# A change to a kernel

A Trainium2 kernel in Tile. Each change is traced through the code before it is run; then its result is given, and at the end why.

## The inputs

From the reference program:

~~~python
D_MODEL = 1024
BATCH = 1
SEQ = 256
DEPTH = 2
GRID_W = 64
CTX_LEN = 256
HEAD_DIM = 64
ATTN_WIDTH = D_MODEL // 2
N_HEADS = ATTN_WIDTH // HEAD_DIM
KV_HEADS = N_HEADS // 4
Q_PER_KV = N_HEADS // KV_HEADS
KV_WIDTH = KV_HEADS * HEAD_DIM
WINDOW = 128
ATTN_BLOCK = WINDOW
ATTN_SCALE = HEAD_DIM ** -0.5
ROPE_BASE = 10000.0
ROPE_PAIRS = HEAD_DIM // 4
SSM_WIDTH = D_MODEL // 4
SSM_GROUP = 16
SSM_GROUPS = SSM_WIDTH // SSM_GROUP
SSM_STATE = 64
LOG_DT_MIN = math.log(1e-3)
LOG_DT_MAX = math.log(1e-1)
CONV_WIDTH = D_MODEL // 4
CONV_K = 3
MIX_WIDTH = ATTN_WIDTH + SSM_WIDTH + CONV_WIDTH
Q_END = ATTN_WIDTH
K_END = Q_END + KV_WIDTH
V_END = K_END + KV_WIDTH
U_END = V_END + SSM_WIDTH
GB_END = U_END + CONV_WIDTH
GC_END = GB_END + CONV_WIDTH
IN_COLS = GC_END + CONV_WIDTH
SPLITS = (Q_END, K_END, V_END, U_END, GB_END, GC_END)
D_FF = ((8 * D_MODEL // 3 + 127) // 128) * 128
MACARON = 0.5
N_MOD = 9
EPS = 1e-6
NEG_INF = -1e30
~~~

The reference program's inputs, by name, type and shape:

~~~text
x: float32 [1, 256, 1024]
c: float32 [1, 1024]
ctx: float32 [1, 256, 1024]
c_ctx: float32 [1024]
w_ada: float32 [2, 1024, 9216]
b_ada: float32 [2, 9216]
norm_pre: float32 [2, 3, 1024]
norm_post: float32 [2, 3, 1024]
ffn_w_gate: float32 [2, 2, 1024, 2816]
ffn_w_up: float32 [2, 2, 1024, 2816]
ffn_w_down: float32 [2, 2, 2816, 1024]
w_in: float32 [2, 1024, 1792]
w_out: float32 [2, 1024, 1024]
attn_sink: float32 [2, 8]
ssm_lambda_re: float32 [2, 2, 16, 64]
ssm_lambda_im: float32 [2, 2, 16, 64]
ssm_log_step: float32 [2, 2, 16]
ssm_b_re: float32 [2, 2, 16, 64, 16]
ssm_b_im: float32 [2, 2, 16, 64, 16]
ssm_c_re: float32 [2, 2, 16, 16, 64]
ssm_c_im: float32 [2, 2, 16, 16, 64]
ssm_d: float32 [2, 256]
ssm_w_glu: float32 [2, 256, 256]
ssm_b_glu: float32 [2, 256]
conv_w: float32 [2, 3, 256]
~~~

## The kernel

This version passes the check below. Parts that the changes do not touch are left out, as marked.

~~~python
import math
from contextlib import ExitStack, contextmanager
import concourse.bass as bass
import concourse.tile as tile
from concourse import mybir
from concourse._compat import with_exitstack
F32 = mybir.dt.float32
F32R = mybir.dt.float32r
BF16 = mybir.dt.bfloat16
I32 = mybir.dt.int32
AF = mybir.ActivationFunctionType
OP = mybir.AluOpType
AX = mybir.AxisListType
PSUM = bass.MemoryType.PSUM
ENG = mybir.EngineType
NOSYNC = mybir.DependencyInfo(mybir.DependencyClass.NoSync, mybir.DependencyReason.DATA)
DRAM = bass.MemoryType.DRAM
D = 1024
KD = 8
NF = 22
NL = 2
SEQ = 256
CTX = 256
T = 512
EPS = 1e-6
SCALE = 64 ** -0.5
CH = 8
FGROUPS = (tuple(range(0, 5)), tuple(range(5, 10)), tuple(range(10, 15)), tuple(range(15, 22)))
RF = -27.0 / 1024
MAGIC_ROUND = 12582912.0
RAW = 4
WB = 6
FIRST = 3
SKEW_IN = 4
SLOTS = 39
ORDERED = (ENG.DVE, ENG.Activation, ENG.Pool, ENG.SP)
PO = (0, 1)
PI = (0, 1)
IP = ((), ())
KPAIRS = ((4, 5), (0, 1), (2, 6), (7, 3))
LP = (0, 1)
LT = 4
QSPLIT = (True, False)
PROG = (
    "q1 t10 u t10 U v t8 s0 t12 t8 t9 q0 q3 t11 k t12 s1 S2 w2 t9 t13 t11 t13 o0 S0 S5 T2 b0 q2 o1 V2 T5 w1 S1 b1 "
    "T0 w0 V5 S8 V0 T1 S11 e000 e050 e040 S3 T8 e210 e250 e100 e150 e140 V1 e110 e010 V8 w3 g S4 T11 e220 e120 e260 "
    "e060 e020 e340 e320 e160 e360 e270 e070 e170 w4 T3 V11 w5 T4 e370 e350 e300 e200 e130 e030 y10 e400 e240 y00 "
    "e330 S6 e310 e440 e470 e430 e410 e420 e450 V3 y30 e460 S7 e230 e550 y20 e500 T6 w7 e570 w6 e510 y40 e630 e660 "
    "e750 e540 e520 S10 e720 e740 e650 T7 e560 e760 e770 e700 S9 V6 e640 e730 e620 V4 e741 e610 e600 e771 e711 T9 "
    "e710 e670 e530 e611 y50 e751 V7 T10 e721 e361 y60 e621 e541 e701 y70 e651 e761 x0 z W1 V10 V9 e551 e601 e671 z "
    "e571 e631 e521 e731 e511 e561 e461 e661 e371 e641 e421 e201 y61 e241 W0 e341 e411 e531 e441 e301 e221 e431 "
    "e401 e451 e311 e471 e501 e331 z e131 e321 e121 e351 e251 e271 y71 e231 e261 e001 e211 y41 y51 z e161 e011 e151 "
    "e101 y31 e171 y21 e111 e141 y11 e021 e051 e071 e031 e041 e061 y01 x1",
    "t10 t8 S0 u t10 U S1 s0 r r t9 r r t8 r t12 v t12 t9 T0 S3 s1 S2 t11 T1 t11 V0 t13 t13 r r S4 r o0 S5 T2 S6 V1 "
    "o1 b0 r T4 V2 T3 V4 r b1 T5 S7 V5 r V3 T6 e001 e105 r e104 e011 e004 e100 r T7 e005 e002 e014 e101 e000 e012 g "
    "V7 r V6 e016 e006 e013 e017 e007 e015 e003 e107 e010 x0 e115 e102 e103 e114 e106 e112 e111 e117 e116 e113 e110 "
    "x1",
)
QP = ()
LPF = 4
TORD = (ENG.Activation, ENG.DVE)
UD = ((1, 0),)
UP = (1, 3, 5, 7)
KORD = (0, 4, 1, 5, 2, 6, 3, 7)
DTA = (5.1, 7.0, 6.64)
YB = (2.2, 2.9, 12.6)
YP = (45.0, 8.0, 4.12, 5.43, 8.37, 8.88, 12.75)
YS = ((6.42, 1.34, 4.28, 18.82, 6.31, 3.09, 0.29, 3.43, 7.65), (6.0, 2.0, 4.0, 16.0, 16.0, 4.0, 2.0, 4.0, 8.0))
YA = (1.0, 5.0, 0.1)
ND = 3
NDL = 2
FD = 1
class Trunk:
    def __init__(self, ctx, tc, a, out):
        self.tc, self.nc, self.a, self.out = tc, tc.nc, a, out
        self.n = 0
        self.streams = []
        self.pause = False
        P = lambda name, bufs, **k: ctx.enter_context(tc.tile_pool(name=name, bufs=bufs, **k))
        self.const = P("const", 1)
        self.slots = P("slots", SLOTS)
        self.small = P("small", 2)
        self.wpool = P("w", WB)
        self.mm = P("mm", 6, space=PSUM)
        self.ms = P("ms", 2, space=PSUM)
        self.dram = P("dram", 1, space=DRAM)
    def nm(self, s):
        self.n += 1
        return f"{s}_{self.n}"
    def slot(self, s="s", dt=F32, shape=(128, 512)):
        return self.slots.tile(list(shape), dt, name=self.nm(s), tag="s")
    def ps(self, s="p"):
        return self.mm.tile([128, 512], F32, name=self.nm(s), tag="mm")
    def pm(self, s="m"):
        return self.ms.tile([128, 512], F32, name=self.nm(s), tag="ms")
    def cst(self, name, shape, dt=F32):
        return self.const.tile(list(shape), dt, name=name)
    def tiny(self, s, w, dt=F32):
        return self.small.tile([128, w], dt, name=self.nm(s), tag=f"t_{s}_{w}_{dt}")
    def carve(self, s, w, dt=F32):
        if not self.scratch:
            t = self.slot("scr")
            self.scratch = [t[:, i * w:(i + 1) * w] for i in range(512 // w)]
        t = self.scratch.pop()
        return t if dt == F32 else t.bitcast(dt)
    def wraw(self, src, cols=1024):
        w = self.wpool.tile([128, 1024], F32, name=self.nm("wr"), tag="wr", bufs=RAW)
        self.nc.sync.dma_start(w[:, :cols], src)
        return w
    def wsplit(self, src, cols=1024, pool=False):
        nc = self.nc
        w = self.wraw(src, cols)
        h = self.wpool.tile([128, 1024], F32R, name=self.nm("wh"), tag="wh")
        nc.scalar.activation(h[:, :cols], w[:, :cols], AF.Copy)
        lo = self.wpool.tile([128, 1024], F32R, name=self.nm("wl"), tag="wl")
        eng = nc.gpsimd if pool else nc.vector
        eng.tensor_tensor(lo[:, :cols], w[:, :cols], h.bitcast(F32)[:, :cols], op=OP.subtract)
        return h, lo
    def split(self, x, lo, hi, pool=False):
        nc = self.nc
        xh = self.slot("xh", F32R)
        nc.scalar.activation(xh[:, lo:hi], x[:, lo:hi], AF.Copy)
        xl = self.slot("xl", F32R)
        (nc.gpsimd if pool else nc.vector).tensor_tensor(xl[:, lo:hi], x[:, lo:hi], xh.bitcast(F32)[:, lo:hi], op=OP.subtract)
        return xh, xl
    def mm3(self, p, w, acts, lo, hi, ks=None, start=True, stop=True, o=None):
        nc = self.nc
        o = lo if o is None else o
        po = p[:, o:o + hi - lo]
        wh, wl = w
        last = len(acts) - 1
        for i, (xh, xl) in enumerate(acts):
            k = ks[i] if ks else i
            c = slice(k * 128, k * 128 + 128)
            mm = lambda a_, x_, st, sp: nc.tensor.matmul(po, a_[:, c], x_[:, lo:hi], start=st, stop=sp,
                                                         skip_group_check=True)
            mm(wh, xh, start and i == 0, False)
            mm(wh, xl, False, False)
            mm(wl, xh, False, stop and i == last)
            self.tick(3 * (hi - lo) / 2370)
    def side(self, *gens, low=False):
        q = [list(gens), 0.0, 0.0, low]
        self.streams.append(q)
        return q
    def advance(self, q):
        while q[0]:
            try:
                q[2] = next(q[0][0])
                q[1] = 0.0
                return
            except StopIteration:
                q[0].pop(0)
        if q in self.streams:
            self.streams.remove(q)
    def tick(self, dt):
        for q in list(self.streams):
            if self.pause and q[3]:
                continue
            q[1] += dt
            if q[1] >= q[2]:
                self.advance(q)
    def drain(self, q):
        while q[0]:
            self.advance(q)
# ... lines 165 to 212 left out
    def conditioning(self):
        for s in range(2):
            self.nc.sync.dma_start(self.sb[:, s], self.a["cvec"][s:s + 1, :].to_broadcast([128, D]))
            self.nc.scalar.activation(self.sb[:, s], self.sb[:, s], AF.Silu)
    def ada_dot(self, w, l, m, b, s):
        self.nc.vector.scalar_tensor_tensor(self.junk, w, 1.0, self.sb[:, s], op0=OP.mult, op1=OP.mult,
                                            accum_out=self.mod[l][:, m, b, s:s + 1])
    def ada_end(self, l, m, bs, src=None):
# ... lines 221 to 223 left out
        mod = self.mod[l][:, m, bs]
        col = lambda x: x[:, bs, None].to_broadcast([128, n, 2])
        o = self.gs[l][s_][:, bs] if m % 3 == 1 else mod
        mod = mod if src is None else src
# ... lines 228 to 238 left out
    def ada(self, l, m, dt):
        first = 1 if l == NL - 1 and m >= 5 else 0
        if first:
            self.nc.gpsimd.memset(self.mod[l][:, m], 0.0)
        for b in range(KD):
            w = self.wraw(self.a["w_ada"][l, m, b])
            for s in range(first, 2):
                self.ada_dot(w, l, m, b, s)
            yield dt
        self.ada_end(l, m, slice(0, KD))
        yield 0.1
    def rstd_bcast(self, parts, lo, hi):
        nc = self.nc
        nb = (hi - lo) // 128
        p = parts if not isinstance(parts, tuple) else self.colsum(None, parts[0], lo, hi, True, False)
        if isinstance(parts, tuple):
            self.colsum(p, parts[1], lo, hi, False, True)
        v = self.tiny("v", 4)[:, :nb]
        nc.vector.tensor_scalar(v, p[:, :nb], 1.0 / (D * RF), EPS, op0=OP.mult, op1=OP.add)
# ... lines 258 to 294 left out
        return rb, (p[:, :256], p[:, 256:], rb[:, 256:])
    def colsum(self, p, t, lo, hi, first, last):
        p = p or self.pm("ss")
        for b in range((hi - lo) // 128):
            self.nc.tensor.matmul(p[:, b:b + 1], t[:, lo + b * 128:lo + (b + 1) * 128], self.rf[:, 0:1],
                                  start=first and b == 0, stop=last, skip_group_check=True)
        return p
    def square_acc(self, acc, src, n, lo, hi, last, sq):
        nc = self.nc
        if n == 0:
            nc.scalar.activation(acc[:, lo:hi], src[:, lo:hi], AF.Square)
        elif n == KD - 1:
            nc.scalar.activation(last[:, lo:hi], src[:, lo:hi], AF.Square)
        else:
            nc.scalar.activation(sq, src[:, lo:hi], AF.Square)
            nc.vector.tensor_tensor(acc[:, lo:hi], acc[:, lo:hi], sq, op=OP.add)
# ... lines 311 to 327 left out
    def newH(self):
        return [(self.slot("hh", F32R), self.slot("hl", F32R)) for _ in range(KD)]
# ... lines 330 to 361 left out
    def rows(self):
        nc = self.nc
        l = NL - 1
        for i in range(2):
            p = self.pm("pr")
            nc.tensor.matmul(p[:KD, :128], self.pv[l][i + 1][:, :, 1], self.ident, start=True, stop=True)
            t = self.slots.tile([128, 512], F32, name=self.nm("bt"), tag="bt", bufs=2)[:KD, :128]
            nc.scalar.activation(t, p[:KD, :128], AF.Copy)
            dr = self.dram.tile([KD, 128], F32, name=self.nm("pvr"))
# ... lines 371 to 390 left out
    def tail(self, t, y, i, U=None):
# ... lines 392 to 430 left out
    def mmr(self, p, act, w, t, o, start, stop):
        c = slice(CTX + t * 128, CTX + t * 128 + 128)
        (xh, xl), (wh, wl) = act, w
        mm = lambda x_, a_, st, sp: self.nc.tensor.matmul(p, x_[:, c], a_[:, o:o + 512], start=st, stop=sp,
                                                          skip_group_check=True)
        mm(xh, wh, start, False)
        mm(xl, wh, False, False)
        mm(xh, wl, False, stop)
    def ffn_last(self, U, pend):
        nc, a = self.nc, self.a
# ... lines 441 to 443 left out
        def glu(f, p):
            G[f] = self.slot("xh", F32R), self.slot("xl", F32R)
            gh, gl = G[f]
            g = self.slot("g")[:, lo:]
            u = p[:, 256:]
            nc.scalar.activation(g, p[:, :256], AF.Silu)
            nc.vector.tensor_tensor(u, g, u, op=OP.mult)
            nc.scalar.activation(gh[:, lo:], u, AF.Copy)
            nc.vector.tensor_tensor(gl[:, lo:], u, gh.bitcast(F32)[:, lo:], op=OP.subtract)
        def weights(f):
            return [self.wsplit(a["wgu"][l, 1, i, f], pool=i in LP or f < LPF) for i in range(2)]
        def down(f, t, h):
            if not y:
                y.extend([self.ps("yr") for _ in range(2)] for _ in range(2))
            if f not in wd:
                wd[f] = self.wsplit(a["wdr"][f], pool=2 in LP)
            self.mmr(y[t][h], G[f], wd[f], t, h * 512, f == 0, f == NF - 1)
        W = []
        for f in range(2):
            for i, tag in enumerate(("wh", "wl")):
                w = self.wpool.tile([128, 1024], F32, name=self.nm("wf"), tag=tag)
# ... lines 465 to 480 left out
        H = self.newH()
# ... lines 482 to 503 left out
    def skewed(self, units, H, pend, done):
        W = {}
        for i, (span, q) in enumerate(pend):
            self.drain(q)
            lo, hi, s = span
            use = [n for n, u in enumerate(units) if s in u[1]]
            have = list(W)[-(WB // 2):] if i else []
            use = [n for n in have[::-1] if n in use] + [n for n in use if n not in have]
            first = use[:2]
            for n in first:
                if n not in have:
                    W[n] = units[n][0]()
            ps = [self.ps("sk") for _ in first]
            for k in range(KD):
# ... lines 518 to 522 left out
            for n in use[2:]:
                if n not in have:
                    W[n] = units[n][0]()
                p = self.ps("sk")
                for h, w in enumerate(W[n]):
                    self.mm3(p, w, H, lo, hi, None, h == 0, True, h * 256)
                done(n, p, span)
    def ffn(self, l, j, H, pend, nxt, order=None):
# ... lines 531 to 534 left out
        for gi, fs in enumerate(FGROUPS):
            G = {}
            def glu(f, pg, pu, lo, hi, late=False):
                if f not in G:
                    G[f] = self.slot("xh", F32R), self.slot("xl", F32R)
                gh, gl = G[f]
                g = (self.own("tbb1") if late else self.slot("g"))[:, lo:hi]
                nc.scalar.activation(g, pg, AF.Silu)
                nc.vector.tensor_tensor(pu, g, pu, op=OP.mult)
                nc.scalar.activation(gh[:, lo:hi], pu, AF.Copy)
                nc.vector.tensor_tensor(gl[:, lo:hi], pu, gh.bitcast(F32)[:, lo:hi], op=OP.subtract)
            def weights(f, pool=True):
                return [self.wsplit(a["wgu"][l, j, i, f], pool=pool and i in PI) for i in range(2)]
            def gate_up(f, ws, lo, hi, late=False):
                ps = [self.ps("pgu") for _ in range(2)]
                for p, w in zip(ps, ws):
                    self.mm3(p, w, H, lo, hi)
                glu(f, ps[0][:, lo:hi], ps[1][:, lo:hi], lo, hi, late)
            rest = fs
            if gi == 0 and not isinstance(pend, list):
                rest = fs[FIRST:]
                new = lambda s: self.wpool.tile([128, 1024], F32R, name=self.nm(s), tag=s)
# ... lines 557 to 567 left out
            elif gi == 0:
                rest = fs[SKEW_IN:]
                units = [(lambda f=f: weights(f), (0, 1)) for f in fs[:SKEW_IN]]
                self.skewed(units, H, pend, lambda n, p, span: glu(fs[n], p[:, :256], p[:, 256:], *span[:2]))
            if gi == 0:
                self.pause = False
            for f in rest:
                ws = weights(f, gi == 0 and f != fs[FIRST] * FD)
# ... lines 576 to 582 left out
            def evac(d, lo, hi, c=0):
                if gi == 0:
                    nc.scalar.activation(y[d][:, lo:hi], pd[d][:, lo:hi], AF.Copy)
                else:
                    nc.vector.tensor_tensor(y[d][:, lo:hi], y[d][:, lo:hi], pd[d][:, lo:hi], op=OP.add)
                if lastg:
                    self.square_acc(yacc, y[d], c, lo, hi, ysq, pd[d][:, lo:hi])
            def down(d):
                return self.wsplit(a["wd"][2 * l + j, d, :, fs[0] * 128:(fs[-1] + 1) * 128], n * 128,
                                   pool=lastg and d % 2 in PO)
            def downs(ds, lo, hi):
                for ks in (range(n - 1), range(n - 1, n)):
                    for d in ds:
                        if not ks.start:
                            if d not in wd:
                                wd[d] = down(d)
                            pd[d] = self.ps("pd")
                        self.mm3(pd[d], wd[d], acts[ks.start:ks.stop], lo, hi, ks, ks.start == 0, ks.stop == n)
            if not lastg:
                downs(range(ND), 0, T)
# ... lines 603 to 607 left out
            H2 = self.newH()
            yacc, ysq = (self.own("tvv", 2) for _ in range(2))
            for q in [q for q in self.streams if q[3]]:
                self.drain(q)
# ... lines 612 to 629 left out
    def own(self, tag, bufs=1):
        return self.slots.tile([128, 512], F32, name=self.nm(tag), tag=tag, bufs=bufs)
# ... lines 632 to 654 left out
    def ssm_params(self):
# ... lines 656 to 679 left out
        pw = self.wpool.tile([128, 1024], F32, name=self.nm("pw"), tag="wr", bufs=RAW)[:, :2 * 9 * w]
# ... lines 681 to 722 left out
        self.pw = [self.dram.tile([128, 512], F32, name=self.nm("pw")) for _ in range(2)]
# ... lines 724 to 728 left out
        for _ in range(2):
            v.tensor_tensor(self.m8, self.m8, self.m8, op=OP.mult)
        u8 = self.un
        for _ in range(3):
# ... lines 733 to 742 left out
        def like(x):
            if len(x.shape) == 3:
                return x.rearrange("p (a b) -> p a b", a=orr.shape[1])
            return x
# ... lines 747 to 753 left out
    def ssm_tables(self, l):
        nc, a, g = self.nc, self.a, self.nc.gpsimd
        dr = lambda s, n=1024: self.dram.tile([128, n], F32, name=self.nm(s))
        tb = self.own
        for gh in range(2):
            self.M[l, gh] = dr("M")
# ... lines 760 to 803 left out
        zd = self.dram.tile([256, 240], F32, name=self.nm("Z"))
        for gq in range(4):
            gs = slice(4 * gq, 4 * gq + 4)
            ws = slice(4 * gq, 4 * gq + 4)
            VV = []
# ... lines 809 to 893 left out
    def ssm_chunks1(self, u):
        nc = self.nc
        ut = []
        for half in range(2):
            t = self.wpool.tile([128, 1024], F32, name=self.nm("ut"), tag="wr", bufs=RAW)
# ... lines 899 to 911 left out
    def ssm_chunks2(self, ut):
        nc = self.nc
        U = []
# ... lines 915 to 927 left out
    def ssm_states(self, l, gh, U):
        nc = self.nc
        v = nc.vector
        E, pe = [], []
        for ri in range(2):
            w = self.wraw(self.W[l, gh, ri])
            p = self.ps("pe")
            for i in range(8):
                for d in range(2):
                    hf = slice(64 * d, 64 * d + 64)
                    nc.tensor.matmul(p[hf, i * 64:(i + 1) * 64], w[:, i * 128 + 64 * d:i * 128 + 64 * d + 64],
                                     U[8 * gh + i][:, 64 * d:64 * d + 64], start=True, stop=True,
                                     skip_group_check=True, tile_position=(0, 64 * d))
            e = self.own("tx", 2)
            nc.scalar.activation(e, p, AF.Copy)
            E.append(e)
            pe.append(p)
        R = []
        for i in range(3):
            r = self.own("tvv", 2) if i < 2 else self.own("tt")
            nc.sync.dma_start(r, self.R[l, gh, i])
            R.append(r)
        co, si, rho = R
        tt = [self.own("tw"), self.own("tz")]
        X = [self.own("tc"), self.own("tpw")]
        for i in range(2):
            nc.gpsimd.tensor_tensor(tt[i], E[1 - i], si, op=OP.mult)
        for i, o in enumerate((OP.add, OP.subtract)):
            v.tensor_tensor(pe[i], pe[i], co, op=OP.mult)
            v.tensor_tensor(X[i], pe[i], tt[i], op=o)
        Y = [self.own(f"tbb{i}") for i in range(2)]
        for i in range(2):
            v.tensor_tensor_scan(Y[i], rho, X[i], 0.0, op0=OP.mult, op1=OP.add)
        S = [self.slot("S") for _ in range(2)]
        z = lambda x: x.rearrange("p (g c) -> p g c", c=64)
        f, r = slice(0, 64), slice(64, 128)
        for i, o, tags in ((1, OP.add, ("tw", "tz")), (0, OP.subtract, ("tc", "tpw"))):
            tt = [self.own(t) for t in tags]
            nc.gpsimd.tensor_tensor(tt[1], Y[1 - i], si, op=OP.mult)
            v.tensor_tensor(tt[0], Y[i], co, op=OP.mult)
            s, t0, t1 = z(S[i]), z(tt[0]), z(tt[1])
            v.memset(s[f, :, 0:1], 0.0)
            v.memset(s[r, :, 31:32], 0.0)
            v.tensor_tensor(s[f, :, 1:64], t0[f, :, 0:63], t1[f, :, 0:63], op=o)
            v.tensor_tensor(s[r, :, 30::-1], t0[r, :, 0:31], t1[r, :, 0:31], op=o)
            v.tensor_tensor(s[r, :, 63:31:-1], t0[r, :, 31:63], t1[r, :, 31:63], op=o)
        return S
    def ssm_out(self, l, gh, U, S, lo):
        nc = self.nc
        cl = lo // CH
        n = 64 - cl
        m = self.wraw(self.M[l, gh])
        vt = [self.wraw(self.V[l, gh, ri]) for ri in range(2)]
        yt = self.wpool.tile([128, 1024], F32, name=self.nm("yt"), tag="wr", bufs=RAW)
        ng, r = 128 // n, 8 * n // 128
        p = self.ps("py")
        for k in range(r):
            for i in range(3):
                for q in range(ng):
                    g = q * r + k
                    u = S[i - 1][:, g * 64 + cl:g * 64 + 64] if i else U[8 * gh + g][:, cl:64]
                    nc.tensor.matmul(p[n * q:n * q + n, k * 128:k * 128 + 128], u,
                                     (vt[i - 1] if i else m)[:, g * 128:g * 128 + 128], start=i == 0, stop=i == 2,
                                     skip_group_check=True, tile_position=(0, n * q))
        o = yt[:, :128 * r].rearrange("p (j g h) -> p g j h", j=CH, g=r)
        pv = p[:, :128 * r].rearrange("p (g j h) -> p g j h", g=r, j=CH)
        nc.scalar.activation(o[:, :r // 2], pv[:, :r // 2], AF.Copy)
        nc.vector.tensor_copy(o[:, r // 2:], pv[:, r // 2:])
        return yt
    def ssm_back(self, yt, lo):
        nc = self.nc
        cl = lo // CH
        n = 64 - cl
        p = self.ps("pyt")
        pv = p.rearrange("p (c j) -> p c j", j=CH)
        for j in range(CH):
            for q in range(128 // n):
                c = slice(n * q, n * q + n)
                nc.tensor.matmul(pv[c, cl:, j], yt[c, j * n:j * n + n], self.ident[c, c], start=True, stop=True,
                                 skip_group_check=True, tile_position=(n * q, n * q))
        g = self.slot("gelu")[:, lo:]
        x = p[:, lo:]
        nc.scalar.activation(g, x, AF.Square, scale=math.sqrt(0.044715))
        nc.vector.scalar_tensor_tensor(g, g, 1.0, x, op0=OP.add, op1=OP.mult)
        nc.scalar.activation(g, g, AF.Tanh, scale=math.sqrt(2.0 / math.pi))
        nc.vector.scalar_tensor_tensor(g, g, 1.0, x, op0=OP.add, op1=OP.mult)
        return g
    def ssm_glu(self, l, G, cat, lo):
        nc = self.nc
        wg = self.slot("wglu")
        nc.sync.dma_start(wg, self.a["w_glu"][l])
        for half in range(2):
            p = self.ps("pglu")
            for k in range(2):
                nc.tensor.matmul(p[:, lo:], wg[:, k * 256 + half * 128:k * 256 + half * 128 + 128], G[k],
                                 start=k == 0, stop=k == 1)
            o = p[:, lo:]
            nc.scalar.activation(o, o, AF.Tanh, bias=self.misc[:, l, 16 + half:17 + half], scale=0.25)
            nc.vector.scalar_tensor_tensor(o, o, 1.0, G[half], op0=OP.add, op1=OP.mult)
            ch, cl = self.slot("xh", F32R), self.slot("xl", F32R)
            nc.scalar.activation(ch[:, lo:], o, AF.Copy, scale=0.25)
            nc.vector.scalar_tensor_tensor(cl[:, lo:], o, 0.25, ch.bitcast(F32)[:, lo:], op0=OP.mult, op1=OP.subtract)
            cat[6 + half] = ch, cl
    def attn_s(self, l, i, q, k, qt):
        nc = self.nc
        S = [self.ps("S") for _ in range(2)]
        for part in ((qt,) if qt is not None else (0, 1)):
            for ab in range(2):
                pr = slice(64 * ab, 64 * ab + 64)
                if qt is not None:
                    o, qo = S[ab], CTX + qt * 128
                else:
                    o, qo = S[ab][:, part * 256:part * 256 + 256], part * 128
                xy = ((0, 0), (1, 0), (0, 1)) if len(q) > 1 else ((0, 0),)
                for n, (x, y) in enumerate(xy):
                    nc.tensor.matmul(o, q[x][pr, qo:qo + 128], k[y][pr, :o.shape[1]], start=n == 0,
                                     stop=qt is None and n == len(xy) - 1, skip_group_check=True, tile_position=(64 * ab, 0))
        if qt is not None:
            c = 384 if qt == 0 else 256
            for ab in range(2):
                nc.tensor.matmul(S[ab][:, c:c + 128], self.identb, self.trib[:, qt], start=False, stop=True,
                                 skip_group_check=True)
        n = 1 if qt is not None else 2
        w = 512 // n
        mx = self.tiny("mx", 4)
        for ab in range(2):
            nc.vector.tensor_reduce(mx[:, n * ab:n * ab + n], S[ab].rearrange("p (n k) -> p n k", n=n), axis=AX.X,
                                    op=OP.max)
        sink = self.misc[:, l, 4 * i:4 * i + 2 * n] if n == 2 else self.misc[:, l, 4 * i:4 + 4 * i:2]
        cols = [slice(j, j + 1) for j in range(2 * n)]
        nm, es, sm = (self.tiny(t, 4) for t in ("nm", "es", "sm"))
        for c in cols:
            nc.vector.tensor_scalar(nm[:, c], mx[:, c], -SCALE, sink[:, c], op0=OP.mult, op1=OP.min)
        for c in cols:
            nc.vector.tensor_scalar(es[:, c], nm[:, c], sink[:, c], None, op0=OP.subtract)
        Pm = [self.slot("P") for _ in range(2)]
        part = lambda j: Pm[j // n][:, j % n * w:j % n * w + w]
        for j in range(2 * n):
            nc.scalar.activation(part(j), S[j // n][:, j % n * w:j % n * w + w], AF.Exp, bias=nm[:, j:j + 1],
                                 scale=SCALE, accum_out=sm[:, j:j + 1])
        nc.scalar.activation(es[:, :2 * n], es[:, :2 * n], AF.Exp)
        for c in cols:
            nc.vector.tensor_scalar(sm[:, c], sm[:, c], es[:, c], None, op0=OP.add)
        rd = self.tiny("rd", 4)[:, :2 * n]
        nc.vector.reciprocal(rd, sm[:, :2 * n])
        for j in range(2 * n):
            nc.scalar.activation(part(j), part(j), AF.Copy, scale=rd[:, j:j + 1])
        return Pm
    def attn_t(self, Pm, qt):
        nc = self.nc
        PT = []
        for ab in range(2):
            pt = self.pm("pt")
            for j in range(4):
                o = j if qt is not None else 2 * (j % 2) + j // 2
                nc.tensor.transpose(pt[:, o * 128:(o + 1) * 128], Pm[ab][:, j * 128:(j + 1) * 128], self.ident)
            t = self.slot("PT")
            if ab:
                nc.vector.tensor_copy(t, pt)
            else:
                nc.scalar.activation(t, pt, AF.Copy)
            PT.append(t)
        return PT
    def attn_pv(self, PT, vt, cat, i, qt):
        nc = self.nc
        O = self.ps("O")
        nk, w = (4, 128) if qt is not None else (2, 256)
        for kt in range(nk):
            for ab in range(2):
                pr = slice(64 * ab, 64 * ab + 64)
                nc.tensor.matmul(O[pr, :w], vt[:, kt * 128 + 64 * ab:kt * 128 + 64 * ab + 64],
                                 PT[ab][:, kt * w:(kt + 1) * w], start=kt == 0, stop=kt == nk - 1,
                                 skip_group_check=True, tile_position=(0, 64 * ab))
        ch, cl = cat[i]
        o = 0 if qt is None else CTX + qt * 128
        nc.scalar.activation(ch[:, o:o + w], O[:, :w], AF.Copy)
        nc.vector.tensor_tensor(cl[:, o:o + w], O[:, :w], ch.bitcast(F32)[:, o:o + w], op=OP.subtract)
    def mixer(self, l, H, pend, newH):
        nc, a = self.nc, self.a
        last = l == NL - 1
        both = self.spans
        lo = CTX if last else 0
        ev, cat = {}, {}
        def evac(t, p, lo, hi=T):
            if t not in ev:
                ev[t] = self.slot("wi")
            nc.scalar.activation(ev[t][:, lo:hi], p, AF.Copy)
        def rope(t):
            s = ev[t]
            sw = self.slot("sw")
            mask = [(i + 16) % 32 for i in range(32)]
            nc.vector.stream_shuffle(sw[:, 256:], s[:, 256:], mask)
            nc.gpsimd.tensor_tensor(sw[:, 256:], sw[:, 256:], self.ropec[:, 1], op=OP.mult)
            nc.gpsimd.tensor_tensor(s[:, 256:], s[:, 256:], self.ropec[:, 0], op=OP.mult)
            nc.gpsimd.tensor_tensor(s[:, 256:], s[:, 256:], sw[:, 256:], op=OP.add)
        pi = {}
        def tile_in(t):
            if t not in pi:
                pi[t] = self.ps("pw"), self.wsplit(a["w_in"][l, t], pool=t in IP[last])
                self.mm3(pi[t][0], pi[t][1], H[:4], lo, T, range(4), True, False)
                return
            p, w = pi.pop(t)
            self.mm3(p, w, H[4:], lo, T, range(4, 8), False, True)
            evac(t, p[:, lo:], lo)
            if t >= 12:
                conv(t - 12)
        def conv(h):
            z = ev[12 + h]
            cw = self.misc[:, l, 18 + 3 * h:21 + 3 * h]
            nc.gpsimd.tensor_tensor(z[:, lo:], z[:, lo:], ev[10 + h][:, lo:], op=OP.mult)
            o = self.slot("cv")
            nc.gpsimd.tensor_scalar(o[:, lo:], z[:, lo:], cw[:, 1:2], None, op0=OP.mult)
            for slo, shi, _ in (both[1:] if last else both):
                nc.vector.scalar_tensor_tensor(o[:, slo + 1:shi], z[:, slo:shi - 1], cw[:, 0:1], o[:, slo + 1:shi],
                                               op0=OP.mult, op1=OP.add)
                nc.vector.scalar_tensor_tensor(o[:, slo:shi - 1], z[:, slo + 1:shi], cw[:, 2:3], o[:, slo:shi - 1],
                                               op0=OP.mult, op1=OP.add)
            nc.gpsimd.tensor_tensor(o[:, lo:], o[:, lo:], ev[8 + h][:, lo:], op=OP.mult)
            cat[4 + h] = self.split(o, lo, T)
        units = [(lambda t=t: [self.wsplit(a["w_in"][l, t + i], pool=i in PI) for i in range(2)],
                  (1,) if last and t >= 4 else (0, 1)) for t in range(0, 8, 2)]
        def done(n, p, span):
            for h in range(2):
                t = 2 * n + h
                evac(t, p[:, h * 256:h * 256 + 256], span[0], span[1])
                if span[2] == 1 and (t == 2 or t >= 4):
                    rope(t)
        self.skewed(units, H, pend, done)
        u = [ev[0], ev[1]]
        U, ut, vt = [], [], self.slot("vt")
        def vtok():
            pv = self.pm("pvt")
            for tt in range(4):
                nc.tensor.transpose(pv[:, tt * 128:(tt + 1) * 128], ev[3][:, tt * 128:(tt + 1) * 128], self.ident)
            nc.scalar.activation(vt, pv, AF.Copy)
        S, yt, G = [], [], []
        for i in range(4):
            cat[i] = (self.slot("ch", F32R), self.slot("cl", F32R))
        if not last:
            y = [self.slot("y") for _ in range(KD)]
            yacc, ysq = self.slot("yacc"), self.slot("ysq")
        wo, po, ny, H2, out = {}, {}, ([], []), [], []
        def weight(d):
            wo[d] = self.wsplit(a["w_out"][l, d], pool=True)
        def part(d, k, s):
            lo, hi, _ = both[s]
            p, done = po.setdefault((d, s), ([], []))
            if not p:
                p.append(self.ps("po"))
            self.mm3(p[0], wo[d], [cat[k]], lo, hi, [k], not done, len(done) == KD - 1)
            done.append(k)
        def oevac(d, s):
            lo, hi, _ = both[s]
            p = po.pop((d, s))[0][0][:, lo:hi]
            nc.scalar.activation(y[d][:, lo:hi], p, AF.Copy)
            self.square_acc(yacc, y[d], len(ny[s]), lo, hi, ysq, p)
            ny[s].append(d)
        def bound(s):
            if not out:
                H2.extend(newH())
            g = self.boundary(y, (yacc, ysq), l, 1, both[s], (H2, l, 2))
            out.append((both[s], self.side(g) if s else [[g], 0.0, 0.0, False]))
            self.advance(out[s][1])
        qs, ks = {}, []
        def qsplit(i):
            qs[i] = self.split(ev[4 + i], lo, T, pool=i in QP)
        def ksplit():
            ks.extend(self.split(ev[2], 0, T))
        wr, yr, us, q = {}, {}, [], []
        def rows_out(t, h, k):
            i = [k in z for z in KPAIRS].index(True)
            if (h, i) not in wr:
                wr[h, i] = self.wsplit(a["w_outr"][h, i], pool=True)
            p, done = yr.setdefault((t, h), ([], []))
            if not p:
                p.append(self.ps("yr"))
            self.mmr(p[0], cat[k], wr[h, i], t, KPAIRS[i].index(k) * 512, not done, len(done) == KD - 1)
            done.append(k)
        def halves():
            return [us[d // 2][:, d % 2 * 256:d % 2 * 256 + 256] for d in range(KD)]
        def tail(t):
            if not us:
                us.extend(self.slot("u") for _ in range(KD // 2))
            q.append(self.tail(t, [yr[t, h][0][0] for h in range(2)], 0, halves()))
            for _ in range(2 - t):
                next(q[t])
        rows = self.rows() if last else None
        units = [(i, qt) for i in range(4) for qt in ((0, 1) if last else (0, 1, None))]
        P, PT = {}, {}
        def attn_s(n):
            i, qt = units[n]
            if not QSPLIT[last]:
                qs[i] = ev[4 + i],
            P[n] = self.attn_s(l, i, qs[i], ks if QSPLIT[last] else (ev[2],), qt)
        def early_out(n):
            if last:
                rows_out(n // 100, n // 10 % 10, n % 10)
            else:
                part(n // 100, n // 10 % 10, n % 10)
        steps = dict(
            t=tile_in, u=lambda n: ut.extend(self.ssm_chunks1(u)), U=lambda n: U.extend(self.ssm_chunks2(ut)),
            v=lambda n: vtok(), k=lambda n: ksplit(), q=qsplit,
            s=lambda n: S.append(self.ssm_states(l, n, U)), o=lambda n: yt.append(self.ssm_out(l, n, U, S[n], lo)),
            b=lambda n: G.append(self.ssm_back(yt[n], lo)), w=weight, r=lambda n: next(rows, None),
            g=lambda n: self.ssm_glu(l, G, cat, lo), e=early_out, x=tail if last else bound, S=attn_s,
            y=lambda n: oevac(n // 10, n % 10), z=lambda n: self.advance(out[0][1]), W=weight,
            T=lambda n: PT.update({n: self.attn_t(P.pop(n), units[n][1])}),
            V=lambda n: self.attn_pv(PT.pop(n), vt, cat, *units[n]))
        for step in PROG[last].split():
            steps[step[0]](int(step[1:] or 0))
        return (halves(), q) if last else (H2, out)
    @contextmanager
    def in_order(self, *engines):
        ins = self.nc.cur_bb.bb.instructions
        last = ins[-1]
        yield
        prev = {}
        for i in ins[next(k for k in reversed(range(len(ins))) if ins[k] is last) + 1:]:
            if i.engine in engines:
                if i.engine in prev:
                    self.tc.add_manual_dep(i, prev[i.engine], NOSYNC, reason="in_order")
                prev[i.engine] = i.name
    def first(self, H, ws):
        nc, a = self.nc, self.a
        g0, sh = self.gs[0][0], self.mod[0]
        cs = self.slot("cvp")
        nc.gpsimd.memset(cs[:, :256], 0.0)
        cv = cs[:, :256].rearrange("p (k s) -> p k s", k=KD)
        sel = cs[:, 256:258]
        nc.scalar.activation(self.cv, self.cv, AF.Silu)
        nc.vector.tensor_copy(cv[:, :, :2], self.cv)
        rows, xn = {}, {}
        def row(d, *ms):
            if d not in rows:
                rows[d] = self.ps("ad") if d < 2 else self.pm("ad")
            for m in ms or range(2):
                w = self.wraw(a["w_ada0"][d, m])
                for k in range(KD):
                    g = slice(k % 4 * 32, k % 4 * 32 + 32)
                    nc.tensor.matmul(rows[d][g, m * 128:m * 128 + 128], cv[:, k], w[:, k * 128:k * 128 + 128],
                                     start=k < 4, stop=k >= 4, skip_group_check=True, tile_position=(0, k % 4 * 32))
        acc = self.slot("xacc")
        for d in range(KD):
            sq = self.slot("xq") if d else acc
            nc.scalar.activation(sq, self.x[d], AF.Square)
            if d:
                nc.vector.tensor_tensor(acc, acc, sq, op=OP.add)
        row(0, 0)
        p = self.colsum(None, acc, 0, T, True, True)
        nc.vector.tensor_reduce(sel, self.ident.rearrange("p (i s) -> p s i", i=4)[:, :2], axis=AX.X, op=OP.add)
        nc.vector.tensor_copy(self.identb, self.ident)
        def copy(d):
            t = self.own("tx", 2)[:, :256]
            nc.scalar.activation(t, rows[d][:, :256], AF.Copy)
            rows[d] = rows[d], t
        def weights(lo, hi):
            for (h, l_), src in ws:
                w = self.slot("wr0")[:, :hi - lo]
                nc.sync.dma_start(w, src[:, lo:hi])
                nc.scalar.activation(h[:, lo:hi], w, AF.Copy)
                nc.gpsimd.tensor_tensor(l_[:, lo:hi], w, h.bitcast(F32)[:, lo:hi], op=OP.subtract)
        def norm(d):
            xn[d] = self.own(("tw", "tz", "tc")[d % 3])
            for lo, hi in ((0, CTX), (CTX, T)) if d == 0 else ((0, T),):
                nc.vector.tensor_tensor(xn[d][:, lo:hi], self.x[d][:, lo:hi], rb[:, lo:hi], op=OP.mult)
        def sums(d):
            p, t = rows.pop(d)
            o = p[:, None, 256:260]
            for m in range(2):
                nc.tensor.matmul(o[:, 0, 2 * m:2 * m + 2], t[:, m * 128:m * 128 + 128], sel, start=True, stop=True,
                                 skip_group_check=True)
            for m in (1, 0):
                self.ada_end(0, m, slice(d, d + 1), o[:, :, 2 * m:2 * m + 2])
        def out(d):
            xh, xl = H[d]
            h = self.slot("h32")
            for lo, hi, s in self.spans:
                g, b = g0[:, d, s:s + 1], sh[:, 0, d, s:s + 1]
                nc.scalar.activation(xh[:, lo:hi], xn[d][:, lo:hi], AF.Identity, bias=b, scale=g)
                nc.vector.tensor_scalar(h[:, lo:hi], xn[d][:, lo:hi], g, b, op0=OP.mult, op1=OP.add)
            nc.vector.tensor_tensor(xl, h, xh.bitcast(F32), op=OP.subtract)
        gen = self.rstd_bcast(p, 0, T)
        next(gen)
        row(0, 1)
        weights(0, 256)
        copy(0)
        bs = self.bada[:, :, 1::3]
        nc.vector.tensor_scalar(bs, bs, 1.0, None, op0=OP.add)
        sums(0)
        try:
            next(gen)
        except StopIteration as e:
            rb = e.value[0]
        norm(0)
        out(0)
        norm(1)
        row(1)
        copy(1)
        def between(d, n):
            if n == 1 and d < KD - 1:
                sums(d + 1)
                out(d + 1)
                if d < KD - 2:
                    norm(d + 2)
            if n == 4 and d < KD - 2:
                row(d + 2)
                copy(d + 2)
# ... lines 1335 to 1338 left out
        for d in range(KD):
            yield lambda n: between(d, n)
        self.conditioning()
    def run(self):
        self.setup()
        H = self.newH()
        pend = self.first
        self.pause = True
        for l in range(NL):
            last = l == NL - 1
            if l == 0:
                bg = [self.side(*[self.ada(0, m, DTA[0]) for m in (2, 3, 4, 5, 6, 7)], low=True),
                      self.side(self.ssm_params(), self.ssm_tables(0), low=True)]
            else:
                bg = [self.side(*[self.ada(1, m, DTA[2]) for m in (3, 4, 5, 6, 7, 8)], low=True)]
            H2, pend = self.ffn(l, 0, H, pend, (l, 1), self.spans[::-1] if last else None)
            for q in bg:
                self.drain(q)
            H3, pend = self.mixer(l, H2, pend, self.newH)
            if last:
                self.ffn_last(H3, pend)
            else:
# ... lines 1361 to 1366 left out
def trunk_kernel(ctx: ExitStack, tc: tile.TileContext, a, out):
    ctx.enter_context(tc.manual_schedule(engines={mybir.EngineType.PE}))
    Trunk(ctx, tc, a, out).run()
def _pack(i):
    import numpy as np
    f = lambda x: np.ascontiguousarray(np.asarray(x))
    i = {k: np.asarray(v) for k, v in i.items()}
    o = {}
# ... lines 1375 to 1393 left out
    at = w[:, :512].reshape(NL, 2, 4, 64, D).transpose(0, 2, 1, 3, 4).reshape(NL, 512, D)
# ... lines 1395 to 1399 left out
    sk = np.broadcast_to(sk[None, :, :, :, None], (128, NL, 4, 2, 2)).reshape(128, NL, 16)
    pp = lambda x: x.reshape(NL, 2, 128).transpose(2, 0, 1)
    cw = i["conv_w"].reshape(NL, 3, 2, 128).transpose(3, 0, 2, 1).reshape(128, NL, 6)
    o["misc"] = f(np.concatenate([sk, pp(i["ssm_b_glu"]), cw], axis=2))
    lay = lambda x: x.transpose(1, 3, 0, 2).reshape(128, NL * 16)
    ls = np.broadcast_to(i["ssm_log_step"][..., None], (NL, 2, 16, 64))
    o["ssm_par"] = f(np.stack([lay(i["ssm_lambda_re"]), lay(i["ssm_lambda_im"]), lay(ls)], axis=1))
# ... lines 1407 to 1414 left out
    o["k_mask16"] = f(np.tile(np.eye(32, 16, dtype=np.float32), (4, 1)))
# ... lines 1416 to 1431 left out
def build(arrays):
    import concourse.bacc as _bacc
    nc = _bacc.Bacc("TRN2", target_bir_lowering=False, num_devices=1)
    a = {k: nc.dram_tensor(f"in_{k}_dram", v.shape, mybir.dt.from_np(v.dtype), kind="ExternalInput").ap()
         for k, v in arrays.items()}
    out = nc.dram_tensor("out_0_dram", (2, 128, D), F32, kind="ExternalOutput").ap()
    with tile.TileContext(nc, schedule_with_timeline_sim=True) as tc:
        trunk_kernel(tc, a, out)
    return nc
def kernel(**inputs):
    import numpy as _np
    from concourse.bass_utils import run_bass_kernel_spmd as _run
    arrays = _pack(inputs)
    nc = build(arrays)
    r = _run(nc, [{f"in_{k}_dram": v for k, v in arrays.items()}], core_ids=[0])
    got = r.results[0]["out_0_dram"]
    return _np.ascontiguousarray(_np.asarray(got).reshape(1, SEQ, D))
~~~

## The check

Each version is built for the chip and then run in the instruction-level simulator with its race detector on. The run must end, and the outputs must be finite and agree with the reference within bounds. A version can fail by a data race, a semaphore race, a deadlock, NaN or inf, wrong values, a read of memory that it has not written, or a refusal by the build. The simulator fills memory that was never written with NaN and refuses most reads of bytes that still belong to an earlier tile. Tile gives a tile its slot at its first write; tiles of one tag take their slots in the order in which the code first writes them, while other ready work may be reordered; a deadlock over slots is found when the kernel is built.

## Change 1, to the kernel above

~~~diff
--- before.py
+++ after.py
@@ -42,8 +42,8 @@
 LT = 4
 QSPLIT = (True, False)
 PROG = (
-    "q1 t10 u t10 U v t8 s0 t12 t8 t9 q0 q3 t11 k t12 s1 S2 w2 t9 t13 t11 t13 o0 S0 S5 T2 b0 q2 o1 V2 T5 w1 S1 b1 "
-    "T0 w0 V5 S8 V0 T1 S11 e000 e050 e040 S3 T8 e210 e250 e100 e150 e140 V1 e110 e010 V8 w3 g S4 T11 e220 e120 e260 "
+    "q0 t10 k u t10 U q1 S2 v t8 s0 t12 T2 S5 t8 t9 V2 q3 t12 T5 s1 S0 w2 t11 V5 t9 q2 T0 t13 S8 t11 V0 o0 t13 S1 "
+    "b0 o1 w1 b1 w0 T1 S11 e000 e050 e040 S3 T8 e210 e250 e100 e150 e140 V1 e110 e010 V8 w3 g S4 T11 e220 e120 e260 "
     "e060 e020 e340 e320 e160 e360 e270 e070 e170 w4 T3 V11 w5 T4 e370 e350 e300 e200 e130 e030 y10 e400 e240 y00 "
     "e330 S6 e310 e440 e470 e430 e410 e420 e450 V3 y30 e460 S7 e230 e550 y20 e500 T6 w7 e570 w6 e510 y40 e630 e660 "
     "e750 e540 e520 S10 e720 e740 e650 T7 e560 e760 e770 e700 S9 V6 e640 e730 e620 V4 e741 e610 e600 e771 e711 T9 "
~~~

### Trace

1. The diff has one hunk, the first lines of `PROG[0]`. It reorders the layer-0 mixer steps up to `T1 S11`. The counts match: six `t` tiles twice each, q0–q3, k, u, U, v, s0, s1, o0, o1, b0, b1, w0–w2, S0/1/2/5/8/11, T0/1/2/5, V0/2/5. No line of code changes. The order changes for tags `s` (39 slots), `mm` (6 banks), `wr` (4), `wh`/`wl` (6).

2. Are names defined before use? `S2` is unit (0, None) and needs q0 and k; both precede it. `S5` follows q1, `S8` follows q2, `S11` follows q3. `V2` follows v and T2. The second `t12` runs `conv(0)`, reading ev[12], ev[10], ev[8]; the second t10 and t8 come earlier. The second `t13` follows the second t11 and t9. o0 and b0 follow s0, and o1 follows s1. All names exist.

3. `mm` banks: at most two `pw` tiles are open (8 and 12, then 9 and 11, then 11 and 13). Among the others are pairs `S`, `pe`, and single `O`/`py`/`pyt`. With pw9, pw11, two `S` and one `O`, five of six are held. The `pe` pair is freed by DVE work that needs no `s` slot.

4. `wr`: the `ut` tiles still live only across `u t10 U`, and the t10 between is a second half without a load. b0 precedes o1. In `ssm_out`, `yt` is written after the matmuls have read `m` and `vt`. That fits four. `wh`/`wl` hold at most two open tiles plus w0–w2.

5. `s` slots: how wide is `U`? `ssm_chunks2` is partly left out, but `U[8 * gh + i][:, 64 * d:64 * d + 64]` with d in 0, 1 reads 128 columns of each of 16 groups. As F32 that is 2048 columns, four 512-column slots if it comes from `slot`. It cannot be in `wr`: two such tiles beside `m` and two `vt` need five of four. Its tag is not printed.

6. Old order: after conv(0) live are H 16, ev6 1, qs 6, ks 2, vt 1, U 4, S0 2, cat4 2 = 34. s1 brings 36, P of S2 38, ev9 39. Then t13's first half is the last reader of `H[:4]` and frees 8. PE reaches it without needing any P tile, because T2 comes later.

7. New order, same count. Start: H 16 + ev 8 = 24. q0 25, k 26, u 24, t10 25, U 29, q1 30, P2 32, vt for ev3 32, s0 34, PT2 for P2 34, P5 36, ev8 37. V2 swaps PT2 for cat0: its PE reads need no new slot, so 37. q3 38. conv(0): ev12 39, ev10 freed, `o` in, z and ev8 freed, xh/xl in, `o` freed: 38. T5 swaps P5 for PT5; `PT[0]` takes the 39th slot, and P5[0] is then free for `PT[1]`: 38.

8. Now `s1 S0`. S1's two tiles are first written before P0's by code order, and need 40. PT5 is freed only by V5's matmuls on PE. PE order is S0, t11 first half, V5, none waiting on P0, so V5 runs and frees 2: live is 36 + S1 2 = 38.

9. P0[0] takes slot 39, and P0[1] has none. cat1, ev9 and qs2 stand behind it in first-write order. Does anything free a slot? After V5, PE runs t9's second half, which frees nothing as `H[4:]` is still needed by t11 and t13. Next on PE is T0.

10. Could T0 transpose `Pm[0]` and free it? `nc.vector.reciprocal(rd, sm[:, :2 * n])` reads both columns, and column 1 comes from the `Exp` writing P0[1]. The scaling of `Pm[0]` by `rd` thus waits for P0[1], and the transposes wait for the scaling.

11. `t13`, whose first half would free `H[:4]`, stands after T0 on PE, fixed by `manual_schedule`. ev6 goes only by q2, whose xh is later in slot order. U, S0 and S1 wait for o0 and o1, also after T0. The circle is closed: P0[1] waits for a slot, T0 for P0[1], t13 for T0, the slot for t13.

12. Weighing: data order and PSUM close. The `s` tag needs 40 before PE can reach `t13`, against 39, if `U` takes four `s` slots; with two or fewer it would fit. The old order reaches exactly 39, which suits that reading. The forecast is a slot deadlock found at build.

Verdict before the run: it deadlocks (chance of passing: 27 in 100).

### Result

The version deadlocked.

~~~text
DeadlockException: Deadlock detected!
Tile P_930_5320 (needed by I-5322, InstActivation from kernel.py::1066) is waiting for a slot of tag 's' of pool 'slots' (bufs=39); all of that tag's slots are held by P_929_5319, S_863_5035, S_864_5036, S_917_5279, S_918_5280, U_825_4876, U_827_4883, U_829_4890, U_831_4897, ch_791_4786, cl_792_4787, hh_624_3517, hh_626_3519, hh_628_3521, hh_630_3523, hh_632_3525, hh_634_3527, hh_636_3529, hh_638_3531, hl_625_3518, hl_627_3520, hl_629_3522, hl_631_3524, hl_633_3526, hl_635_3528, hl_637_3530, hl_639_3532, vt_790_4785, wi_773_4540, xh_809_4804, xh_815_4827, xh_832_4899, xh_892_5173, xh_896_5199, [cut]
If the tiles on a line above must be live at the same time, raise bufs= for their tag or give some of them another tag.
  line 1445, in kernel: nc = build(arrays)
  line 1438, in build: with tile.TileContext(nc, schedule_with_timeline_sim=True) as tc:
~~~

## Trying a fix

Step 11 found this circle. `P_930_5320` is P0[1] of `S0`; `P_929_5319` is P0[0]. The 16 `hh`/`hl` holders are `H`, four `U` confirm step 5, `wi_773_4540` is likely ev6. The holder list is cut. The first `t13` must precede `T0`.

~~~diff
--- before.py
+++ after.py
@@ -43,5 +43,5 @@
 QSPLIT = (True, False)
 PROG = (
-    "q0 t10 k u t10 U q1 S2 v t8 s0 t12 T2 S5 t8 t9 V2 q3 t12 T5 s1 S0 w2 t11 V5 t9 q2 T0 t13 S8 t11 V0 o0 t13 S1 "
+    "q0 t10 k u t10 U q1 S2 v t8 s0 t12 T2 S5 t8 t9 V2 q3 t12 T5 s1 S0 w2 t11 t13 V5 t9 q2 T0 S8 t11 V0 o0 t13 S1 "
     "b0 o1 w1 b1 w0 T1 S11 e000 e050 e040 S3 T8 e210 e250 e100 e150 e140 V1 e110 e010 V8 w3 g S4 T11 e220 e120 e260 "
     "e060 e020 e340 e320 e160 e360 e270 e070 e170 w4 T3 V11 w5 T4 e370 e350 e300 e200 e130 e030 y10 e400 e240 y00 "
~~~

The first `t13` now needs no P tile of `S0` and no V5 output, and frees the eight slots of `H[:4]` before PE reaches `T0`. Open banks are pw9, pw11, pw13 and the S0 pair, five of six; V5's `O` is the sixth, after slots are free. Later `s` peaks near 39 at ev11, yet V0 frees two without waiting for it. The narrow counts of banks and slots are the risk. Chance of passing: 84 in 100.

The patched version passed the check.

The run confirms that, with the first `t13` moved ahead of `V5` and `T0`, the build completes and the outputs agree; it does not prove the forecast's bank and slot counts, and nothing was run on a chip. The patch cures the fault, keeping the early S2, S5 and S0. It gives up `V5` and `T0` before that half. "The first `t13` must precede `T0`" is too strong: P tiles under another tag could also break the circle.

## Why change 1 failed

Unless `bufs=` is raised or some tiles get another tag, a circular wait over slots is broken only when some holder can be freed without the waiting tile. Two orders decide that here: first writes within tag `s` follow the code, as the check states, and `manual_schedule` fixes the order on PE. Before the change both halves of `t13` ran ahead of T2, so the last read of `H[:4]` depended on no P tile.

On a chip. The build stops while the instructions are being ordered, so no program exists and nothing reaches a chip.

The trace in hindsight. The cause matches the message and the passing run. Step 9 decided it, with 10 and 11, and their count recomputes. No PT tile is among the printed names, as step 8 has it after V5. Step 3 leaves the pair 9 and 12 out of its list of open `pw` tiles, but its bound of two holds for the failing version; the patched version opens three, 9, 11 and 13. Step 5 rested on left-out lines of `ssm_chunks2`; the four `U` names settle the doubt that step 12 had left open. Steps 3 and 4 named no second fault, and none showed once the slots were free.

To carry over. When steps of a program with a fixed PE order are moved, count the live tiles of the shared tag at each first write. Check that the PE step that would free slots does not stand behind one that needs the waiting tile.
